# A change to a kernel

A Trainium2 kernel in Tile. Each change is traced through the code before it is run; then its result is given, and at the end why.

## The inputs

From the reference program:

~~~python
D_MODEL = 1024
BATCH = 1
SEQ = 512
DEPTH = 1
D_MIX = D_MODEL
D_S5 = D_MIX // 2
S5_GROUP = 16
N_S5_GROUPS = D_S5 // S5_GROUP
S5_STATE = 64
D_GDN = D_MIX - D_S5
GDN_HEAD_DIM = 128
N_GDN_HEADS = D_GDN // GDN_HEAD_DIM
CONV_WIDTH = 4
CHUNK = 64
D_IN = D_S5 + 4 * D_GDN + 2 * N_GDN_HEADS
N_EXPERT_GROUPS = 4
EXPERTS_PER_GROUP = 8
N_EXPERTS = N_EXPERT_GROUPS * EXPERTS_PER_GROUP
TOP_K_IN_GROUP = 2
D_EXPERT = D_MODEL // 4
N_MOD = 6
EPS = 1e-6
DEPTH_2 = 2
N_META = 16
BLOCK = 128
PAD = BLOCK - N_META
D_RNN = D_MODEL
LRU_BLOCKS = 8
LRU_BS = D_RNN // LRU_BLOCKS
LRU_C = 8.0
CONV_A = 4
N_Q_HEADS = 16
N_KV_HEADS = 2
HEAD_DIM = 64
Q_PER_KV = N_Q_HEADS // N_KV_HEADS
WINDOW = 128
Q_DIM = N_Q_HEADS * HEAD_DIM
KV_DIM = N_KV_HEADS * HEAD_DIM
EVEN_IN = 2 * D_RNN + Q_DIM + 2 * KV_DIM
EVEN_MIX = D_RNN + Q_DIM
D_SSM = 2 * D_MODEL
SSD_HEADDIM = 64
SSD_HEADS = D_SSM // SSD_HEADDIM
SSD_GROUPS = 8
SSD_HPG = SSD_HEADS // SSD_GROUPS
SSD_STATE = 128
CONV_C = 4
def setup_inputs(seed=0):
    out = dict(first_inputs(seed))
    for name, value in second_inputs(seed + 1).items():
        if name != "x":
            out[name + "_2"] = value
    return out
def setup_inputs(seed=0):
    import zlib
    import numpy as np
    out = dict(_drawn_inputs(seed))
    spreads = {}
    factors = {'norm1_g': 3.403,
     'lam_re': 64.0,
     'log_step': 101.464,
     's5_b_re': 158.568,
     's5_b_im': 150.832,
     's5_c_re': 167.456,
     's5_c_im': 157.536,
     'w_glu': 2.837,
     'b_glu': 64.0,
     'gdn_norm_g': 3.889,
     'l0_lru_b_a_2': 33.578,
     'l0_lru_b_x_2': 8.0,
     'l0_ffn_conv_b_2': 5.375,
     'l1_ssm_conv_b_2': 7.726,
     'l1_ffn_conv_b_2': 8.0,
     'norm2_g': 6.214,
     'lam_im': 35.304}
    for name, (base, spread) in spreads.items():
        noise = np.random.default_rng([zlib.crc32(name.encode()), seed]).standard_normal(out[name].shape)
        drawn = base * np.exp(spread * noise) if base else spread * noise
        out[name] = jnp.asarray(drawn.astype(out[name].dtype))
    for name, factor in factors.items():
        out[name] = (out[name] * factor).astype(out[name].dtype)
    return out
~~~

## The kernel

This version passes the check below. Parts that the changes do not touch are left out, as marked.

~~~python
from contextlib import ExitStack, contextmanager
import concourse.bass as bass
import concourse.tile as tile
from concourse import mybir
F32 = mybir.dt.float32
F32R = mybir.dt.float32r
BF16 = mybir.dt.bfloat16
I32 = mybir.dt.int32
U32 = mybir.dt.uint32
AF = mybir.ActivationFunctionType
ALU = mybir.AluOpType
AX = mybir.AxisListType
PSUM = bass.MemoryType.PSUM
DRAM = bass.MemoryType.DRAM
EPS = 1e-6
D = 1024
T1 = 512
T2 = 528
NMETA = 16
UNIT = 1024
def f32(ap):
    return ap.bitcast(F32)
class Stream:
    def __init__(self, kb, ra=4, sa=2):
        self.kb, self.ra, self.sa = kb, ra, sa
        self.units = []
# ... lines 27 to 32 stand in the diff
        name, ap, split, width = self.units[self.nd]
        n = ap.shape[-1] if len(ap.shape) == 2 else ap.shape[-1] * ap.shape[-2]
        t = self.kb.wp.tile([128, UNIT], F32, tag="raw", bufs=self.kb.braw, name=f"raw{self.nd}")
        dst = t[:, :n]
        if len(ap.shape) == 3:
            dst = dst.rearrange("p (a b) -> p a b", a=ap.shape[1])
        self.kb.nc.sync.dma_start(dst, ap)
        self.raw[self.nd] = (t, n)
        self.nd += 1
    def _split(self):
        i = self.ns
        name, ap, split, width = self.units[i]
        t, n = self.raw.pop(i)
        nc = self.kb.nc
        if split:
            hi = self.kb.wp.tile([128, UNIT], F32R, tag="whi", bufs=self.kb.bw, name=f"whi{i}")
# ... lines 49 to 55 stand in the diff
        self.ns += 1
    def ensure(self, i):
        last = len(self.units) - 1
        while self.nd <= min(i + self.ra, last):
            self._load()
        if self.stop is not None:
            last = min(last, self.stop - 1)
        while self.ns <= min(i + self.sa, last):
            self._split()
    def take(self, name):
# ... lines 66 to 69 left out
        return self.parts.pop(i)
class PE:
    def __init__(self, tc):
        self.tc, self.fixed, self.last = tc, False, None
    def _add(self, ins):
        if self.fixed:
            if self.last is not None:
# ... lines 77 to 85 left out
    def transpose(self, *a, **k):
        return self._add(self.tc.nc.tensor.transpose(*a, **k))
class KB:
    def __init__(self, tc, ctx, args):
# ... lines 90 to 92 left out
        self.wp = ctx.enter_context(tc.tile_pool(name="wp", bufs=1))
        self.cp = ctx.enter_context(tc.tile_pool(name="cp", bufs=1))
        self.sp = ctx.enter_context(tc.tile_pool(name="sp", bufs=1))
# ... lines 96 to 120 left out
    def ps(self, tag="acc"):
        return self.pp.tile([128, self.nb, 512], F32, tag=tag, bufs=self.nps[tag], name=self.name("ps"))
    def aux(self):
        return self.ps("aux")
    def bank(self, tag):
        return self.pp.tile([128, 512], F32, tag=tag, bufs=self.nps[tag], name=self.name("pb"))
    def sb(self, shape, dt, tag, bufs):
        return self.sp.tile(shape, dt, tag=tag, bufs=bufs, name=self.name(tag))
    def phase(self, name):
        return self.tc.tile_pool(name=name, bufs=1, reuse_waits="tile")
    def x8(self, dt=F32):
        return self.sb([128, 8, T2], dt, "x8", 4)[:, :, :self.T]
    def row(self, pool, tag, bufs, dt=F32):
        return pool.tile([128, self.T], dt, tag=tag, bufs=bufs, name=self.name(tag))
    def consts(self, vecs, cst):
# ... lines 136 to 140 left out
        self.ident = self.C("ident")
# ... lines 142 to 155 left out
    def mm_step(self, ps, w, xh, xl, j, k, first, last):
        mm = self.pe.matmul
        hi, lo, m = w
        wh, wl = hi[:, j * m:(j + 1) * m], lo[:, j * m:(j + 1) * m]
# ... lines 160 to 165 left out
    def gemm(self, xh, xl, jobs, group=2, fine=False):
        i = 0
        while i < len(jobs):
# ... lines 169 to 198 left out
    def square_into(self, acc, src, first, eng=None):
        nc = self.nc
        if first:
            nc.scalar.activation(acc, src, AF.Square)
            return
        t = self.sb([128, self.T], F32, "sq", 2)
        if len(acc.shape) == 3:
            t = self.hv(t)
        nc.scalar.activation(t, src, AF.Square)
        (eng or nc.vector).tensor_tensor(acc, acc, t, op=ALU.add)
    def rstd(self, acc, n, eps=EPS):
        return self.bcast(*self.rstd_cols(acc, n, eps))
    def rstd_cols(self, acc, n, eps=EPS):
        nc = self.nc
        T = self.T
        starts = list(range(0, T - 127, 128))
        if T % 128:
            starts.append(T - 128)
        m = len(starts)
        ps = self.aux()
        for c, s in enumerate(starts):
            self.pe.matmul(ps[:, 0, c:c + 1], acc[:, s:s + 128], self.C("ones1"), start=True, stop=True)
        ms = self.sb([128, 8], F32, "ms", 2)
        nc.vector.tensor_scalar(ms[:, :m], ps[:, 0, :m], 1.0 / n, eps, op0=ALU.mult, op1=ALU.add)
        return self.rsqrt(ms[:, :m], m), starts
    def rsqrt(self, ms, m):
        nc = self.nc
        r0 = self.sb([128, 32], F32, "r0", 2)[:, :m]
        t = self.sb([128, 32], F32, "r1", 2)[:, :m]
        r = self.sb([128, 32], F32, "r2", 2)[:, :m]
# ... lines 229 to 234 left out
    def bcast(self, r, starts):
        nc = self.nc
        ps = self.aux()
        done = 0
        for c, s in enumerate(starts):
            e = s + 128
            while done < e:
                hi = done // self.H[0][1]
                off = done - hi * self.H[0][1]
                n = min(e - done, self.H[0][1] - off)
                self.pe.matmul(ps[:, hi, off:off + n], r[:, c:c + 1].to_broadcast([128, 128]),
                                 self.ident[:, done - s:done - s + n], start=True, stop=True)
                done += n
        return ps
    def residual(self, y, rps, h, gpre):
        nc = self.nc
        xh, xl = self.x8(F32R), self.x8(F32R)
        acc = self.sb([128, self.T], F32, "acc", 2)
# ... lines 253 to 257 left out
    def prenorm_chunk(self, h, k, gpre, xh, xl, acc):
        nc = self.nc
        g = gpre(k)
        nc.scalar.activation(xh[:, k], h[:, k], AF.Copy, scale=g)
        nc.vector.scalar_tensor_tensor(xl[:, k], h[:, k], g, f32(xh[:, k]), op0=ALU.mult, op1=ALU.subtract)
        self.square_into(acc, h[:, k], k == 0, nc.gpsimd)
    def rstd_sb(self, acc, n):
        rp = self.rstd(acc, n)
        r = self.sb([128, self.T], F32, "rstd", 1)
        self.nc.scalar.activation(self.hv(r), self.pv(rp), AF.Copy)
# ... lines 268 to 282 left out
def ffn(kb, pool, lay, xh, xl, acc, state):
# ... lines 284 to 288 left out
    def conv_in(q, ps):
        x = kb.row(pool, "fx", 2)
        nc.vector.tensor_tensor(kb.hv(x), kb.pv(ps), kb.hv(box["r"]), op=ALU.mult)
        a = kb.row(pool, "fa", 3)
# ... lines 293 to 298 left out
        def f(ps):
            if "r" not in box:
                box["r"] = kb.rstd_sb(acc, D)
            a = conv_in(c, ps)
            nc.scalar.activation(a, a, AF.Gelu_apprx_tanh)
            gcur[c] = a
        return f
    def evac_u(c):
        def f(ps):
            a = conv_in(22 + c, ps)
            g = gcur.pop(c)
            nc.vector.tensor_tensor(a, a, g, op=ALU.mult)
            ah[c] = kb.row(pool, "ah", 12, F32R)
            al[c] = kb.row(pool, "al", 12, F32R)
            nc.scalar.activation(ah[c], a, AF.Copy)
            nc.vector.tensor_tensor(al[c], a, f32(ah[c]), op=ALU.subtract)
# ... lines 315 to 319 left out
    yacc = kb.sb([128, T], F32, "acc", 2)
    kb.psum(3, 1)
    def evac_d(hf, m):
        def f(ps):
            y = box["y"]
            if hf == 0:
                nc.scalar.activation(kb.hv(y[:, m]), kb.pv(ps), AF.Copy)
                return
            nc.vector.tensor_tensor(kb.hv(y[:, m]), kb.pv(ps), kb.hv(y[:, m]), op=ALU.add)
            kb.square_into(yacc, y[:, m], m == 0)
            nc.scalar.activation(y[:, m], y[:, m], AF.Copy, scale=kb.V(f"{lay}_ffn_post_norm", m))
# ... lines 331 to 333 left out
    y = box["y"] = kb.x8()
# ... lines 335 to 355 left out
def exp_small(kb, out, x, n, r, i):
    ts, tt, stt = kb.nc.vector.tensor_scalar, kb.nc.vector.tensor_tensor, kb.nc.vector.scalar_tensor_tensor
    ts(r, x, 88.0, -87.3, op0=ALU.min, op1=ALU.max)
    ts(n, r, 1.4426950408889634, MAGIC, op0=ALU.mult, op1=ALU.add)
    ts(n, n, MAGIC, None, op0=ALU.subtract)
# ... lines 361 to 365 left out
        tt(out, out, r, op=ALU.mult)
# ... lines 367 to 370 left out
    tt(out, out, i.bitcast(F32), op=ALU.mult)
    ts(n, x, -87.3, None, op0=ALU.is_ge)
    tt(out, out, n, op=ALU.mult)
GELU_C = 0.7978845608028654
def gelu2(kb, out, x, t):
    nc = kb.nc
    nc.scalar.activation(t, x, AF.Square)
# ... lines 378 to 402 left out
def l0_mixer(kb, pool, xh, xl, acc, state):
# ... lines 404 to 407 left out
    def lru(dt=F32):
        return kb.row(pool, "lru", 14, dt)
    def pt(shape, tag, bufs, dt=F32):
        return pool.tile(shape, dt, tag=tag, bufs=bufs, name=kb.name(tag))
# ... lines 412 to 436 left out
        def f(ps):
            if j % 4 == 0:
                load_wax(j // 4)
            x = kb.row(pool, "tx", 2)
            scaled(ps, x)
            c = kb.row(pool, "tc", 2)
            cw = lambda t: kb.V("l0_lru_conv_w", t * 8 + j)
            nc.scalar.activation(c, x, AF.Identity, bias=kb.V("l0_lru_conv_b", j), scale=cw(3))
            for s in (1, 2, 3):
                nc.vector.scalar_tensor_tensor(c[:, s:], x[:, :-s], cw(3 - s), c[:, s:], op0=ALU.mult, op1=ALU.add)
            if j % 2 == 0:
                R2[j // 2] = pt([128, 2, T], "S", 3)
            r = R2[j // 2][:, j % 2]
            mn = kb.row(pool, "tm", 1)
            U[j] = lru()
            for w, b in ((0, "l0_lru_b_a"), (1, "l0_lru_b_x")):
                for t0, n in kb.H:
                    p = kb.bank("g")[:, :n]
                    t = slice(t0, t0 + n)
                    nc.tensor.matmul(p, wax[w][:, 128 * (j % 4):128 * (j % 4) + 128], c[:, t], start=True, stop=True)
                    if w == 0:
                        nc.scalar.activation(mn[:, t], p, AF.Relu, bias=nb[:, j:j + 1], scale=-1.0)
                        nc.scalar.activation(r[:, t], p, AF.Abs, bias=kb.V(b, j))
                    else:
                        nc.scalar.activation(U[j][:, t], p, AF.Tanh, bias=hb[:, j:j + 1], scale=0.5)
            nc.scalar.activation(r, r, AF.Tanh, scale=0.5)
            nc.scalar.activation(mn, mn, AF.Exp, scale=-1.0)
            nc.vector.scalar_tensor_tensor(r, r, 1.0, mn, op0=ALU.add, op1=ALU.mult)
            nc.vector.scalar_tensor_tensor(U[j], U[j], 1.0, c, op0=ALU.add, op1=ALU.mult)
        return f
    def recurrence(js):
        A = {}
        R = R2[js[0] // 2]
# ... lines 470 to 477 left out
        nc.scalar.activation(R, R, AF.Sqrt, scale=0.25)
# ... lines 479 to 487 left out
        nc.vector.tensor_tensor(lo, src, f32(hi), op=ALU.subtract)
# ... lines 489 to 498 left out
        def f(ps):
            x = kb.row(pool, "tx", 2)
            scaled(ps, x)
            hilo(qh[:, j], ql[:, j], x)
# ... lines 503 to 512 left out
        ps = [kb.bank("t") for _ in range(2)]
# ... lines 514 to 536 left out
        ps = kb.bank("t").rearrange("p (a b) -> p a b", a=2)
# ... lines 538 to 548 left out
    def attention_block(i):
        t0, n = QB[i]
        lo = max(NMETA, t0 - 128)
# ... lines 552 to 564 left out
        ps = kb.bank("t")
# ... lines 566 to 572 left out
    def softmax(blk, kv, j0):
        t0, n, nk, kk, kc, ch, vh, vl, dist = blk
        S = pt([128, 4, 248], "S", 3)
# ... lines 576 to 615 left out
    def attention():
        todo = None
        for i in range(len(QB)):
            blk = attention_block(i)
            for kv in range(2):
                for j0 in (0, 4):
                    S = softmax(blk, kv, j0)
                    if todo:
                        values(*todo)
                    todo = (blk, kv, j0, S)
# ... lines 626 to 629 left out
        def f(ps):
            x, q = kb.row(pool, "tx", 2), kb.row(pool, "tc", 2)
            scaled(ps, x)
            gelu2(kb, x, x, q)
            nc.vector.scalar_tensor_tensor(U[j], x, 0.5, U[j], op0=ALU.mult, op1=ALU.mult)
        return f
    kb.psum(2, 1, g=2)
# ... lines 637 to 642 left out
    kb.psum(2, 0, s=2, t=2)
    attention_meta()
    yacc = kb.sb([128, T], F32, "acc", 2)
    y = {}
    def evac_oa(m):
        def f(ps):
            y[m] = lru()
            nc.scalar.activation(kb.hv(y[m]), kb.pv(ps), AF.Copy)
        return f
    def evac_ob(m):
        def f(ps):
            nc.vector.tensor_tensor(kb.hv(y[m]), kb.pv(ps), kb.hv(y[m]), op=ALU.add)
            kb.square_into(yacc, y[m], m == 0)
            nc.scalar.activation(y[m], y[m], AF.Copy, scale=kb.V("l0_mix_post_norm", m))
# ... lines 657 to 689 left out
def l1_mixer(kb, pool, dram, xh, xl, acc, state):
    nc = kb.nc
    kb.psum(2, 1, s=2)
    T = kb.T
    box = {}
    def pt(shape, tag, bufs, dt=F32):
        return pool.tile(shape, dt, tag=tag, bufs=bufs, name=kb.name(tag))
    def row():
        return kb.row(pool, "row", 12)
    def scaled(ps, dst, m=128):
# ... lines 700 to 712 left out
        d, t1, t2, t3, sp, cs = r
# ... lines 714 to 724 left out
        nc.vector.tensor_tensor(t2, t2, sp, op=ALU.mult)
# ... lines 726 to 735 left out
    R = {}
    def evac_conv(key, q):
        def f(ps):
            x = kb.row(pool, "tx", 2)
            scaled(ps, x)
            c = row()
            cw = lambda t: kb.V("l1_ssm_conv_w", t * 32 + q)
            nc.scalar.activation(c, x, AF.Identity, bias=kb.V("l1_ssm_conv_b", q), scale=cw(3))
            for s in (1, 2, 3):
                nc.vector.scalar_tensor_tensor(c[:, s:], x[:, :-s], cw(3 - s), c[:, s:], op0=ALU.mult, op1=ALU.add)
            nc.scalar.activation(c, c, AF.Silu)
            R[key] = c
        return f
    def evac_z(q):
        def f(ps):
            c = row()
            scaled(ps, c)
            nc.scalar.activation(c, c, AF.Silu)
            R["z", q] = c
# ... lines 755 to 786 left out
    Y = [kb.x8() for _ in range(2)]
    def ssd(g):
        B, C = R.pop(("B", g)), R.pop(("C", g))
        xs = [R.pop(("x", 2 * g + i)) for i in range(2)]
        ps = kb.bank("s").rearrange("p (c n) -> p c n", c=4)
# ... lines 792 to 797 left out
        ps = kb.aux().rearrange("p a b -> p (a b)")[:, 84:84 + T]
# ... lines 799 to 814 left out
        nc.vector.tensor_tensor(v(xw[:, 0]), v(p0[:, :256]), cols_[:, 1, 0, h4, None].to_broadcast([128, 4, 64]),
                                op=ALU.mult)
        for i in range(2):
            p1 = kb.bank("s").rearrange("p (c n) -> p c n", c=4)
            for c in range(1, 5):
                t0, n = CK[c]
                nc.tensor.transpose(p1[:n, c - 1], xs[i][:, t0:t0 + n], kb.ident)
# ... lines 822 to 824 left out
            nc.vector.tensor_tensor(v4(xd[:L1, 1:, f]), v4(p1[:L1]),
                                    cols_[:L1, 0, 1:, h2, None].to_broadcast([L1, 4, 2, 64]), op=ALU.mult)
            nc.vector.tensor_tensor(v4(xw[:L1, 1:, f]), v4(p1[:L1, :3]),
                                    cols_[:L1, 1, 1:4, h2, None].to_broadcast([L1, 3, 2, 64]), op=ALU.mult)
        pv = pt([128, 4, 256], "pv", 1)
        cd = P.pop(("cd", g))
        for c2 in range(2):
            ps = kb.bank("s")
            for c in (2 * c2, 2 * c2 + 1):
# ... lines 834 to 836 left out
                if c == 0:
                    nc.scalar.activation(pv[:, 0], st, AF.Copy)
                    continue
                nc.vector.tensor_tensor(v(pv[:, c]), v(pv[:, c - 1]), cd[:, :, c - 1:c].to_broadcast([128, 4, 64]),
                                        op=ALU.mult)
                nc.vector.tensor_tensor(pv[:, c], st, pv[:, c], op=ALU.add)
        gacc = kb.sb([128, T], F32, "acc", 2)
        ys = []
        for i in range(2):
            d = P.pop(("d", g, i))
            for n, w in ((L0, slice(0, L0)), (L1, slice(L0, T))):
                nc.vector.tensor_tensor(d[:n, :, w], d[:n, :, w],
                                        cbm[:n, None, w].to_broadcast([n, 2, w.stop - w.start]), op=ALU.mult)
# ... lines 850 to 860 left out
            t, e = kb.row(pool, "ty", 2), P.pop(("e", g, i))
            y = Y[g // 4][:, q % 8]
            ys.append(y)
# ... lines 864 to 866 left out
            nc.vector.tensor_tensor(y, y, R.pop(("z", q)), op=ALU.mult)
# ... lines 868 to 878 left out
    yacc = kb.sb([128, T], F32, "acc", 2)
    y = {}
    def split(u, hi, lo):
        for k in range(8):
            q = 8 * u + k
            g = kb.V("l1_gate_norm", q)
            src = Y[u][:, k]
            nc.scalar.activation(hi(k), src, AF.Copy, scale=g)
            nc.vector.scalar_tensor_tensor(lo(k), src, g, f32(hi(k)), op0=ALU.mult, op1=ALU.subtract)
    def evac_o(u, m):
        def f(ps):
            if u == 0:
                y[m] = row()
                nc.scalar.activation(kb.hv(y[m]), kb.pv(ps), AF.Copy)
                return
            nc.vector.tensor_tensor(kb.hv(y[m]), kb.pv(ps), kb.hv(y[m]), op=ALU.add)
            kb.square_into(yacc, y[m], m == 0)
            nc.scalar.activation(y[m], y[m], AF.Copy, scale=kb.V("l1_mix_post_norm", m))
        return f
    for u in range(2):
        hi8 = kb.x8(F32R)
        if u == 0:
            lo8 = kb.x8(F32R)
            lo = lambda k, t=lo8: t[:, k]
        else:
            two = [pt([128, 2, T], tag, n, F32R) for tag, n in (("dec", 3), ("dec", 3), ("dec", 3), ("bc", 2))]
            lo = lambda k: two[k // 2][:, k % 2]
        hi = lambda k, t=hi8: t[:, k]
        split(u, hi, lo)
        yield from kb.gemm(hi, lo, [([(f"l1o{u}{m}", 8)], evac_o(u, m)) for m in range(8)], group=1)
# ... lines 909 to 911 left out
def ada_plan(S, a, b, k):
    for hf in range(2):
        S.plan(f"ada{b}{k}{hf}", a["w_ada"][b, k, hf], split=False)
class Ada:
    def __init__(self, kb, cs, mod):
        self.kb, self.cs, self.mod = kb, cs, mod
        self.ps = None
    def step(self, b, k):
        kb, nc = self.kb, self.kb.nc
# ... lines 921 to 928 left out
    def finish(self, b):
        kb, nc, ps = self.kb, self.kb.nc, self.ps
        rows = kb.sb([128, 512], F32, "acc", 2)
        nc.gpsimd.memset(rows, 0.0)
        for r in range(4):
# ... lines 934 to 936 left out
            else:
                nc.scalar.activation(rows[s], ps[s], AF.Copy)
        pt = kb.bank("ada")
        for i in range(4):
            kb.pe.transpose(pt[:, 128 * i:128 * i + 128], rows[:, 128 * i:128 * i + 128], kb.ident)
# ... lines 942 to 945 left out
def modulated(kb, xs, k, s, sh, xh, xl, dst):
    nc = kb.nc
    nc.vector.tensor_scalar(dst, xs, s, sh, op0=ALU.mult, op1=ALU.add)
    nc.scalar.activation(xh[:, k], dst, AF.Copy)
    nc.vector.tensor_tensor(xl[:, k], dst, f32(xh[:, k]), op=ALU.subtract)
class S5:
    def __init__(self, kb, pool, dram, big, tab):
        self.kb, self.pool, self.dram, self.nc = kb, pool, dram, kb.nc
# ... lines 954 to 957 left out
    def pt(self, shape, tag, bufs, dt=F32):
        return self.pool.tile(shape, dt, tag=tag, bufs=bufs, name=self.kb.name(tag))
    def cmul(self, o, a, b, t):
        tt = self.nc.vector.tensor_tensor
        tt(t[0], a[0], b[0], op=ALU.mult)
        tt(t[1], a[1], b[1], op=ALU.mult)
        tt(o[0], t[0], t[1], op=ALU.subtract)
        tt(t[0], a[0], b[1], op=ALU.mult)
        tt(t[1], a[1], b[0], op=ALU.mult)
        tt(o[1], t[0], t[1], op=ALU.add)
    def params(self):
        kb, nc, pt = self.kb, self.nc, self.pt
# ... lines 970 to 977 left out
        tt, ts, stt = nc.vector.tensor_tensor, nc.vector.tensor_scalar, nc.vector.scalar_tensor_tensor
        ei = pt([128, 32], "s5i", 1, I32)
        exp_small(kb, st, ls, t0, t1, ei)
        tt(ar, lr, st, op=ALU.mult)
        tt(ai, li, st, op=ALU.mult)
        exp_small(kb, mag, ar, t0, t1, ei)
        tt(rho, mag, mag, op=ALU.mult)
        tt(rho, rho, rho, op=ALU.mult)
        tt(rho, rho, rho, op=ALU.mult)
        import math
        ts(n, ai, 1.0 / (2 * math.pi), MAGIC, op0=ALU.mult, op1=ALU.add)
        ts(n, n, MAGIC, None, op0=ALU.subtract)
        c1 = 6.28125
        c2 = math.floor((2 * math.pi - c1) * 2 ** 20) / 2 ** 20
        c3 = 2 * math.pi - c1 - c2
        for cc in (c1, c2, c3):
# ... lines 994 to 997 left out
        tt(t0, t0, t0, op=ALU.mult)
# ... lines 999 to 1005 left out
        for k in (1, 2, 4):
            tmp = [big[i][:, :32 * k].rearrange("p (j g) -> p j g", g=32) for i in range(2)]
            bc = lambda ap: ap[:, None].to_broadcast([128, k, 32])
            self.cmul((P[:, 0, 8 - 2 * k:8 - k], P[:, 1, 8 - 2 * k:8 - k]), (P[:, 0, 8 - k:8], P[:, 1, 8 - k:8]),
                      (bc(P[:, 0, 8 - k]), bc(P[:, 1, 8 - k])), tmp)
        tt(t0, lr, lr, op=ALU.mult)
        tt(t1, li, li, op=ALU.mult)
        tt(t0, t0, t1, op=ALU.add)
# ... lines 1014 to 1019 left out
        for k in (1, 2, 4):
            tmp = [big[i][:, :32 * k].rearrange("p (j g) -> p j g", g=32) for i in range(2)]
            bc = lambda ap: ap[:, None].to_broadcast([128, k, 32])
# ... lines 1023 to 1040 left out
        while k < 64:
            tmp = [big[i][:, :32 * k].rearrange("p (g j) -> p g j", g=32) for i in range(2)]
            bc = lambda ap: ap[:, :, None].to_broadcast([128, 32, k])
# ... lines 1044 to 1047 left out
        sg = kb.c1("sgn")
# ... lines 1049 to 1062 left out
        tt(self.Dm, v[:, :, None].to_broadcast([16, 32, 16]),
           kb.ident[:16, None, :16].to_broadcast([16, 32, 16]), op=ALU.mult)
    def matrices(self, e):
        kb, nc, pt = self.kb, self.nc, self.pt
# ... lines 1067 to 1069 left out
        tt = nc.vector.tensor_tensor
        def build(dst, tmp, f, n, i0, i1):
            bf = lambda x: x[:, :n, g].rearrange("p j g -> p g j")[..., None].to_broadcast([128, 4, n, 16])
            bm = lambda x: m[:, x][:, :, None].to_broadcast([128, 4, n, 16])
# ... lines 1074 to 1081 left out
        ps = kb.bank("s").rearrange("p (g m) -> p g m", g=4)
        for i in range(4):
            nc.tensor.transpose(ps[:, i], BT[:, i].rearrange("p s h -> p (s h)"), kb.ident)
        B = pt([128, 4, 128], "s5B", 1)
        nc.scalar.activation(B, ps, AF.Copy)
        ps = kb.bank("s").rearrange("p (g m) -> p g m", g=4)
# ... lines 1088 to 1100 left out
    def inputs(self, q, ps):
        nc, pt = self.nc, self.pt
        u = pt([128, 8, 64], "s5u", 1)
        nc.scalar.activation(u, ps[:, 0].rearrange("p (b s) -> p s b", s=8), AF.Copy)
# ... lines 1105 to 1108 left out
    def states(self, e, r, M):
        kb, nc, pt = self.kb, self.nc, self.pt
        B, G, T = M
        g = slice(4 * e, 4 * e + 4)
        tt = nc.vector.tensor_tensor
        c, s = self.c[:, g], self.s[:, g]
        v4 = lambda ap: ap.rearrange("p (g b) -> p g b", g=4)
        perm = kb.c1("perm")
        ps = kb.bank("s")
# ... lines 1118 to 1120 left out
        nc.scalar.activation(V, ps[:, :256], AF.Copy)
        ps = kb.bank("s")
        nc.tensor.matmul(ps[:, :256], perm, V, start=True, stop=True)
        tt(v4(W), v4(ps[:, :256]), s, op=ALU.mult)
        tt(v4(V), v4(V), c, op=ALU.mult)
        tt(V, V, W, op=ALU.add)
        for i in range(4):
            nc.vector.tensor_tensor_scan(V[:, 64 * i:64 * i + 64],
                                         self.rho[:, 4 * e + i:4 * e + i + 1].to_broadcast([128, 64]),
                                         V[:, 64 * i:64 * i + 64], 0.0, op0=ALU.mult, op1=ALU.add)
        ps = kb.bank("s")
# ... lines 1132 to 1135 left out
        tt(v4(V), v4(V), c, op=ALU.mult)
        tt(x[:, :, 1:], v4(V), v4(W), op=ALU.subtract)
        return x
    def outputs(self, q, e, r, x, M):
        kb, nc, pt = self.kb, self.nc, self.pt
        B, G, T = M
        ps = kb.bank("s")
# ... lines 1143 to 1149 left out
    def row(self, q, r):
        nc, pt, kb = self.nc, self.pt, self.kb
        for e in (2 * q, 2 * q + 1):
            M = self.matrices(e)
            re = r[:, 4 * (e % 2):4 * (e % 2) + 4]
            self.outputs(q, e, re, self.states(e, re, M), M)
        y = self.Y[:, q].rearrange("p (t b) -> p t b", t=8)
        nc.scalar.dma_start(y, self.yd[q].rearrange("t h g b -> (h g) t b"))
        flat = self.Y[:, q]
        gelu2(kb, flat, flat, pt([128, 512], "s5g", 1))
        return flat
    def glu(self, ys):
        kb, nc, pt = self.kb, self.nc, self.pt
        z = kb.x8(F32R)
        zh, zl = ([z[:, 4 * i + q] for q in range(4)] for i in range(2))
        for q, y in enumerate(ys):
            nc.vector.tensor_scalar(y, y, 0.5, None, op0=ALU.mult)
            nc.scalar.activation(zh[q], y, AF.Copy)
            nc.vector.tensor_tensor(zl[q], y, f32(zh[q]), op=ALU.subtract)
        def evac(m):
            def f(ps):
                t = pt([128, 512], "s5g", 1)
                nc.scalar.activation(t, ps[:, 0], AF.Sigmoid, bias=kb.V("b_glu", m))
                nc.vector.tensor_tensor(t, ys[m], t, op=ALU.mult)
                nc.scalar.activation(ys[m].rearrange("p (b t) -> p t b", t=8)[:, ::-1], t.rearrange("p (t b) -> p t b", t=8),
                                     AF.Copy)
            return f
        yield from kb.gemm(lambda k: zh[k], lambda k: zl[k], [([(f"glu{m}", 4)], evac(m)) for m in range(4)], group=1,
                           fine=True)
class GDN:
    def __init__(self, kb, pool, out):
        self.kb, self.pool, self.nc, self.out = kb, pool, kb.nc, out
# ... lines 1182 to 1192 stand in the diff
        self.col = pt([128, 5, 4, 4], "gcol", 1)
        t = pt([128, 5, 4, 4], "gtmp", 1)
        x, sp, t1, t2, t3 = (t[:, i] for i in range(5))
# ... lines 1196 to 1205 stand in the diff
        kb.pe.matmul(flat(p[:, 1]), kb.C("ones1").to_broadcast([128, 128]), flat(x), start=True, stop=True)
        g = self.col[:, 0]
        nc.vector.tensor_copy(g, p[:, 0])
        tt(t1, p[:, 1], g, op=ALU.subtract)
        nc.scalar.activation(self.col[:, 2], t1, AF.Exp)
        nc.scalar.activation(self.col[:, 4], p[:, 1], AF.Exp)
# ... lines 1212 to 1217 stand in the diff
            c = self.pt([128, 512], "gc", 4)
            p = ps[:, 0]
            cw = lambda t: kb.V("conv_w", t * 12 + q)
            with kb.tc.high_priority():
                nc.scalar.activation(c, p, AF.Copy, scale=cw(3))
                for s in (1, 2, 3):
                    nc.vector.scalar_tensor_tensor(c[:, s:], p[:, :-s], cw(3 - s), c[:, s:], op0=ALU.mult, op1=ALU.add)
            nc.scalar.activation(c, c, AF.Silu)
            self.R[key] = c
        return f
    def gate_z(self, h):
        def f(ps):
            z = self.pt([128, 512], "gz", 2)
            self.nc.scalar.activation(z, ps[:, 0], AF.Silu)
            self.R["z", h] = z
        return f
    def head(self, h):
        kb, nc, pt = self.kb, self.nc, self.pt
        tt = nc.vector.tensor_tensor
        c4 = lambda ap: ap.rearrange("p (c t) -> p c t", c=4)
        bank = lambda: c4(kb.bank("g"))
# ... lines 1239 to 1281 stand in the diff
                kb.pe.transpose(ps[:, c], v[:, c], kb.ident)
# ... lines 1283 to 1293 stand in the diff
            for c in range(4):
                kb.pe.matmul(ps[:, c], k[:, c], q[:, c], start=True, stop=True)
# ... lines 1296 to 1304 stand in the diff
                    kb.pe.transpose(ps[:, c], Lm[:, c], kb.ident)
                else:
                    kb.pe.matmul(ps[:, c], Lm[:, c], T[:, c], start=True, stop=True)
            W = row("gT", 2) if T is None else row("gW")
            tt(W, I4, ps, op=ALU.subtract)
# ... lines 1310 to 1318 stand in the diff
            if m < 128:
                p0 = bank()
                for c in range(4):
                    kb.pe.matmul(p0[:, c], TT[:, c], W[:, c], start=True, stop=True)
                T = row("gT", 2)
# ... lines 1324 to 1339 stand in the diff
            pv = kb.bank("g")[:, :256]
            kb.pe.matmul(pv[:, :128], TT[:, c], vb[:, c], start=True, stop=c == 0)
            if c:
# ... lines 1343 to 1349 stand in the diff
            if c < 3:
                kb.pe.matmul(pv[:, 128:], kt[:, c], vn, start=True, stop=True)
                S1 = pt([128, 128], "gS", 2)
                if c:
                    nc.vector.scalar_tensor_tensor(S1, S, cl(4)[:, c:c + 1], pv[:, 128:], op0=ALU.mult, op1=ALU.add)
# ... lines 1355 to 1372 stand in the diff
        ada_plan(S, a, 0, k)
    for j, (n, x) in enumerate(MIX1):
        if n == "ab":
            S.plan("ab", a["w_ab"], width=36)
# ... lines 1377 to 1382 left out
    for m in range(8):
        S.plan(f"o1{m}", a["w_out"][m])
def mixer1(kb, pool, dram, mod, state):
    nc, a = kb.nc, kb.a
# ... lines 1387 to 1398 stand in the diff
    for k in range(8):
        ada.step(0, k)
    acc = kb.sb([128, kb.T], F32, "acc", 2)
    for k in range(8):
# ... lines 1403 to 1408 left out
    xh, xl = kb.x8(F32R), kb.x8(F32R)
# ... lines 1410 to 1413 left out
    with kb.later(3000):
        s5 = S5(kb, pool, dram, big, kb.sb([128, 8, T2], F32, "x8", 4))
    Y = s5.Y = state["Y"] = kb.x8()
    gdn = GDN(kb, pool, lambda h: Y[:, 4 + h])
    ys = {}
    def s5_row(h):
        def f(ps):
            r = s5.inputs(h, ps)
            with kb.later(3000):
                ys[h] = s5.row(h, r)
        return f
# ... lines 1425 to 1431 stand in the diff
                f = s5_row(h)
# ... lines 1433 to 1452 stand in the diff
        j += 1
    for done in s5.glu([ys[q] for q in range(4)]):
        step()
    while step():
# ... lines 1457 to 1459 left out
def out1(kb, mod, state):
    nc = kb.nc
    Y = state["Y"]
    yh, yl = kb.x8(F32R), kb.x8(F32R)
    for k in range(8):
        nc.scalar.activation(yh[:, k], Y[:, k], AF.Copy)
        nc.vector.tensor_tensor(yl[:, k], Y[:, k], f32(yh[:, k]), op=ALU.subtract)
    state["hA"] = kb.sb([128, 8, T2], F32, "x8", 4)
    h = state["h"] = state["hA"][:, :, NMETA:]
    nc.scalar.dma_start(h, kb.a["x"])
    acc = state["acc"] = kb.sb([128, kb.T], F32, "acc", 2)
    def evac(m):
        def f(ps):
            nc.vector.scalar_tensor_tensor(h[:, m], ps[:, 0], mod[:, 16 + m:17 + m], h[:, m], op0=ALU.mult, op1=ALU.add)
            kb.square_into(acc, h[:, m], m == 0)
# ... lines 1475 to 1477 left out
def moe(kb, pool, mod, state):
    nc, a, tc = kb.nc, kb.a, kb.tc
    tt, ts, stt = nc.vector.tensor_tensor, nc.vector.tensor_scalar, nc.vector.scalar_tensor_tensor
    kb.psum(2, 2, g=1, u=2, t=1)
    def pt(shape, tag, bufs=1, dt=F32):
        return pool.tile(shape, dt, tag=tag, bufs=bufs, name=kb.name(tag))
# ... lines 1484 to 1491 left out
    def load(n):
        while pos[0] < min(n, len(order)):
# ... lines 1494 to 1498 left out
    h, acc = state["h"], state["acc"]
    rps = kb.rstd(acc, D)
    m = kb.x8()
# ... lines 1502 to 1509 left out
    mh, ml = (flat(kb.sb([128, 8, T2], F32R, "x8", 4)) for _ in range(2))
    for c in range(4):
        for hf in range(2):
            ps = kb.ps()[:, 0]
            for k in range(4):
                nc.tensor.transpose(ps[:, 128 * k:128 * k + 128], m[:, 4 * hf + k, 128 * c:128 * c + 128], kb.ident)
            w = slice(512 * hf, 512 * hf + 512)
            nc.scalar.activation(mh[:, c, w], ps, AF.Copy)
            tt(ml[:, c, w], ps, f32(mh[:, c, w]), op=ALU.subtract)
    lr = pt([128, 512], "PT0")[:36]
    nc.scalar.activation(lr, pr[:36, 0], AF.Copy)
    ps = kb.bank("g")[:, :144].rearrange("p (c e) -> p c e", c=4)
    for c in range(4):
        nc.tensor.transpose(ps[:, c], lr[:, 128 * c:128 * c + 128], kb.ident[:36, :36])
    lg = pt([128, 4, 36], "lg")
    nc.vector.tensor_copy(lg, ps)
    def first(o, x, top, rev, n):
        t = pt([128, 4], "fm", 2)
        tt(o, x, top[:, :, None].to_broadcast([128, 4, n]), op=ALU.is_equal)
        tt(o, o, rev[:, None].to_broadcast([128, 4, n]), op=ALU.mult)
        nc.vector.tensor_reduce(t, o, axis=AX.X, op=ALU.max)
        tt(o, rev[:, None].to_broadcast([128, 4, n]), t[:, :, None].to_broadcast([128, 4, n]), op=ALU.is_equal)
    gl, el = lg[:, :, :4], lg[:, :, 4:].rearrange("p c (g e) -> p c g e", g=4)
    gm, gs, v1, v2, w0, w1, t4 = (pt([128, 4], f"r4{i}") for i in range(7))
# ... lines 1534 to 1536 left out
    tt(ge, gl, gm[:, :, None].to_broadcast([128, 4, 4]), op=ALU.subtract)
# ... lines 1538 to 1540 left out
    tt(se, el, og[..., None].to_broadcast([128, 4, 4, 8]), op=ALU.mult)
    sel, o1, o2 = (pt([128, 4, 8], f"r8{i}") for i in range(3))
    nc.vector.tensor_reduce(sel, se.rearrange("p c g e -> p c e g"), axis=AX.X, op=ALU.add)
    nc.vector.tensor_reduce(v1, sel, axis=AX.X, op=ALU.max)
    first(o1, sel, v1, C("rev"), 8)
    stt(sel, o1, -1e30, sel, op0=ALU.mult, op1=ALU.add)
    nc.vector.tensor_reduce(v2, sel, axis=AX.X, op=ALU.max)
    first(o2, sel, v2, C("rev"), 8)
    tt(w1, v2, v1, op=ALU.subtract)
    nc.scalar.activation(w1, w1, AF.Exp)
    ts(t4, w1, 1.0, None, op0=ALU.add)
    tt(t4, t4, gs, op=ALU.mult)
    nc.vector.reciprocal(w0, t4)
    tt(w1, w1, w0, op=ALU.mult)
    OO = [pt([128, 4, 4, 8], f"OO{i}") for i in range(2)]
    for o, oe in zip(OO, (o1, o2)):
        tt(o, og[..., None].to_broadcast([128, 4, 4, 8]), oe[:, :, None].to_broadcast([128, 4, 4, 8]), op=ALU.mult)
    OO = [o.rearrange("p c g e -> p c (g e)") for o in OO]
    Ob = pt([128, 4, 32], "Ob", 1, BF16)
    tt(Ob, OO[0], OO[1], op=ALU.add)
# ... lines 1561 to 1563 left out
    ps = kb.bank("g")[:, :160].rearrange("p (c e) -> p c e", c=5)
# ... lines 1565 to 1571 left out
    tt(code, ps[:, :4], C("e512")[:, None].to_broadcast([128, 4, 32]), op=ALU.add)
# ... lines 1573 to 1576 left out
        tt(OO[i], OO[i], code, op=ALU.mult)
        nc.vector.tensor_reduce(sl[:, i], OO[i], axis=AX.X, op=ALU.add)
    rows = []
    for x, (src, tag) in enumerate(((sl[:, 0], "sq"), (sl[:, 1], "sq"), (w0, "acc"), (w1, "acc"))):
        rp = kb.bcast(src, [0, 128, 256, 384])
        r = kb.sb([128, 512], F32, tag, 2)
        nc.scalar.activation(r, rp[:, 0], AF.Copy)
        rows.append(r)
# ... lines 1585 to 1587 left out
    nc.vector.tensor_tensor_scan(cum, kb.C("ones1").to_broadcast([128, 32]), cum, 0.0, op0=ALU.mult, op1=ALU.add)
    sj = pt([128, 8, 8], "sj")
    tt(sj, sl.rearrange("p i c -> p (i c)")[:, None].to_broadcast([128, 8, 8]),
       C("j2048")[:, :, None].to_broadcast([128, 8, 8]), op=ALU.subtract)
    macc = m
    def gather(io, s, n):
# ... lines 1594 to 1600 left out
        for k0 in range(0, 8, per):
            ps = kb.bank("g").rearrange("p (k s) -> p k s", k=per)
            for k in range(per):
                f = slice(128 * (k0 + k), 128 * (k0 + k) + 128)
# ... lines 1605 to 1607 left out
            for i, o in enumerate(out):
                nc.scalar.activation(o[:, k0:k0 + per], ps[:, :, 128 * i:128 * i + 128], AF.Copy)
        return out
    def pair(xs, w, pc):
        ps = kb.bank("u")
# ... lines 1613 to 1628 left out
        for f in range(2):
            nc.tensor.transpose(p2[:, f], g[:, 128 * f:128 * f + 128], kb.ident)
        gt = pt([128, 2, 128], "actT", 2)
        nc.scalar.activation(gt, p2, AF.Copy)
        yh, yl = (kb.wp.tile([128, 1024], F32R, tag=t, bufs=kb.bw, name=kb.name(t)) for t in ("whi", "wlo"))
        for n in range(2):
# ... lines 1635 to 1640 left out
            nc.scalar.activation(yh[:, o], py, AF.Copy, scale=ws[:, 0:1])
            stt(yl[:, o], py, ws[:, 0:1], f32(yh[:, o]), op0=ALU.mult, op1=ALU.subtract)
        return yh, yl, PT
    def combine(parts, first):
        for f in range(8):
# ... lines 1646 to 1649 left out
            if first:
                nc.scalar.activation(macc[:, f], ps, AF.Copy)
# ... lines 1652 to 1656 left out
    for p in range(16):
        j = p // 2
        w = []
        for e in (2 * p, 2 * p + 1):
            w.append([W.pop((e, u)) for u in range(6)])
        parts.append(pair(xs[j][p % 2], w, C("pcol")[:, p:p + 1]))
# ... lines 1663 to 1669 left out
    def items(cnt, wtag, bufs):
# ... lines 1671 to 1675 left out
        for x in range(2):
            e, pv, ba = (s[:, x, i:i + 1] for i in range(3))
            if x:
                c1 = pt([128, 1], "itc", 2)
                ts(c1, cnt, 1.0, None, op0=ALU.add)
                cnt = c1
# ... lines 1682 to 1685 left out
            tt(pv, cnt, pv, op=ALU.subtract)
# ... lines 1687 to 1707 left out
    for i in range(NX // 2):
        c = pt([128, 1], "cn", 2)
        nc.vector.memset(c, 2.0 * i)
        parts.append(items(c, "ew", ring))
# ... lines 1712 to 1724 left out
def block1_end(kb, mod, state):
# ... lines 1726 to 1728 left out
    acc = kb.sb([128, kb.T], F32, "acc", 2)
# ... lines 1730 to 1737 left out
    xh, xl = kb.x8(F32R), kb.x8(F32R)
    acc = kb.sb([128, kb.T], F32, "acc", 2)
# ... lines 1740 to 1742 left out
def network(tc, a):
    with ExitStack() as ctx:
        kb = KB(tc, ctx, a)
# ... lines 1746 to 1749 left out
        S = kb.S
# ... lines 1751 to 1768 left out
        xh, xl, acc = block1_end(kb, mod, st)
# ... lines 1770 to 1774 left out
        def reload(d):
            h = kb.x8()
# ... lines 1777 to 1800 left out
def _vec_specs():
    s = []
    for l in ("l0", "l1"):
        for n in ("mix_pre_norm", "mix_post_norm", "ffn_pre_norm", "ffn_post_norm"):
            s.append((f"{l}_{n}", 8))
# ... lines 1806 to 1812 left out
def _layout():
# ... lines 1814 to 1819 left out
    for n, w in (("ident", 128), ("tri", 128), ("ones1", 1), ("mhalf", 32), ("mbias", 32), ("dist0", 120), ("dist1", 224),
# ... lines 1821 to 1843 left out
def pack(np, inp):
# ... lines 1845 to 1848 left out
        elif n in ("c", "norm1_g", "norm2_g", "normf_g", "b_ada", "conv_w", "b_glu", "gdn_norm_g"):
# ... lines 1850 to 1853 left out
        elif n in ("l1_dt_bias", "l1_a_log"):
# ... lines 1855 to 1867 left out
    for i in range(3):
        t0, n = QB[i]
        lo = max(NMETA, t0 - 128)
# ... lines 1871 to 1891 left out
    c1 = np.zeros((128, C1W), np.float32)
    for i, m in enumerate(LV):
        same = p[:, None] // m == p[None] // m
# ... lines 1895 to 1926 left out
    ab = np.zeros((D, 36), np.float32)
# ... lines 1928 to 1966 left out
~~~

## The check

Each version is built for the chip and then run in the instruction-level simulator with its race detector on. The run must end, and the outputs must be finite and agree with the reference within bounds. A version can fail by a data race, a semaphore race, a deadlock, NaN or inf, wrong values, a read of memory that it has not written, or a refusal by the build. The simulator fills memory that was never written with NaN and refuses most reads of bytes that still belong to an earlier tile. Tile gives a tile its slot at its first write; tiles of one tag take their slots in the order in which the code first writes them, while other ready work may be reordered; a deadlock over slots is found when the kernel is built.

## Change 1, to the kernel above

~~~diff
--- before.py
+++ after.py
@@ -27,6 +27,7 @@
         self.pos = self.nd = self.ns = 0
         self.raw, self.parts = {}, {}
         self.stop = None
+        self.lo = kb.nc.gpsimd
     def plan(self, name, ap, split=True, width=128):
         self.units.append((name, ap, split, width))
     def _load(self):
@@ -49,7 +50,7 @@
             lo = self.kb.wp.tile([128, UNIT], F32R, tag="wlo", bufs=self.kb.bw, name=f"wlo{i}")
             with self.kb.tc.high_priority():
                 nc.scalar.activation(hi[:, :n], t[:, :n], AF.Copy)
-                nc.vector.tensor_tensor(lo[:, :n], t[:, :n], f32(hi[:, :n]), op=ALU.subtract)
+                self.lo.tensor_tensor(lo[:, :n], t[:, :n], f32(hi[:, :n]), op=ALU.subtract)
             self.parts[i] = (hi, lo, width)
         else:
             self.parts[i] = (t, None, width)
@@ -1182,11 +1183,13 @@
         self.R = {}
     def pt(self, shape, tag, bufs, dt=F32):
         return self.pool.tile(shape, dt, tag=tag, bufs=bufs, name=self.kb.name(tag))
-    def gates(self, ps):
+    def take_gates(self, ps):
+        self.ab = self.pt([128, 512], "gE", 1)[:36]
+        self.nc.scalar.activation(self.ab, ps[:36, 0], AF.Copy)
+    def gates(self):
         kb, nc, pt = self.kb, self.nc, self.pt
         tt = nc.vector.tensor_tensor
-        ab = pt([128, 512], "gE", 1)[:36]
-        nc.scalar.activation(ab, ps[:36, 0], AF.Copy)
+        ab = self.ab
         p = kb.bank("g")[:, :144].rearrange("p (c x) -> p c x", c=4)
         for c in range(4):
             kb.pe.transpose(p[:, c], ab[:, 128 * c:128 * c + 128], kb.ident[:36, :36])
@@ -1196,10 +1199,12 @@
         hb = lambda n: kb.V(n, 0, 4)[:, None].to_broadcast([128, 4, 4])
         tt(x, p[:, :, :4], hb("dt_bias"), op=ALU.add)
         nc.scalar.activation(t3, p[:, :, 32:36], AF.Tanh, scale=0.5)
+        yield 0
         nc.vector.tensor_scalar(self.col[:, 1], t3, 0.5, 0.5, op0=ALU.mult, op1=ALU.add)
         softplus(kb, sp, x, t1, t2, t3)
         nc.scalar.activation(t1, hb("a_log"), AF.Exp)
         nc.vector.scalar_tensor_tensor(x, sp, -1.0, t1, op0=ALU.mult, op1=ALU.mult)
+        yield 26
         p = kb.bank("g")[:, :32].rearrange("p (a c h) -> p a c h", a=2, c=4)
         flat = lambda ap: ap.rearrange("p c h -> p (c h)")
         kb.pe.matmul(flat(p[:, 0]), kb.C("tri"), flat(x), start=True, stop=True)
@@ -1212,6 +1217,7 @@
         t = self.col[:, 3]
         nc.scalar.activation(t, g, AF.Exp)
         tt(t, t, self.col[:, 1], op=ALU.mult)
+        yield 2
     def conv(self, key, q):
         kb, nc = self.kb, self.nc
         def f(ps):
@@ -1239,43 +1245,43 @@
         row = lambda tag, bufs=1: c4(pt([128, 512], tag, bufs))
         cl = lambda i: self.col[:, i, :, h]
         colb = lambda i: self.col[:, i, :, h, None].to_broadcast([128, 4, 128])
-        k, q, v, z = (self.R.pop((n, h)) for n in "kqvz")
+        k = self.R.pop(("k", h))
         starts = [0, 128, 256, 384]
-        sq = {}
-        for n, x in (("k", k), ("q", q)):
-            sq[n] = kb.sb([128, 512], F32, "sq", 2)
-            nc.scalar.activation(sq[n], x, AF.Square)
-        rk = kb.rstd_cols(sq["k"], 1.0)
-        yield
+        def square(x):
+            t = kb.sb([128, 512], F32, "sq", 2)
+            nc.scalar.activation(t, x, AF.Square)
+            return t
+        rk = kb.rstd_cols(square(k), 1.0)
+        yield 1
         gb = c4(kb.bcast(cl(0), starts)[:, 0])
-        E, Eb, eb = row("gE"), row("gEb"), row("geb")
+        E, eb = row("gE"), row("geb")
         for c in range(4):
             nc.vector.tensor_scalar(E[:, c], gb[:, c], cl(0)[:, c:c + 1], 0.0, op0=ALU.subtract, op1=ALU.min)
         nc.scalar.activation(E, E, AF.Exp)
         nc.scalar.activation(eb, gb, AF.Exp)
         tt(E, E, kb.C("tri")[:, None].to_broadcast([128, 4, 128]), op=ALU.mult)
-        yield
+        yield 1
         tt(k, k, kb.bcast(*rk)[:, 0], op=ALU.mult)
-        yield
-        rq = kb.rstd_cols(sq["q"], 1.0 / 128, 128 * EPS)
-        yield
+        yield 1
         bb = c4(kb.bcast(cl(1), starts)[:, 0])
-        tt(Eb, E, bb, op=ALU.mult)
-        k, q, v = c4(k), c4(q), c4(v)
-        yield
+        L = row("gL")
+        tt(L, E, bb, op=ALU.mult)
+        k = c4(k)
+        yield 1
         ps = bank()
         for c in range(4):
             kb.pe.matmul(ps[:, c], k[:, c], k[:, c], start=True, stop=True)
-        L = row("gL")
-        tt(L, ps, Eb, op=ALU.mult)
-        yield
+        tt(L, ps, L, op=ALU.mult)
+        yield 1
         I4 = kb.ident[:, None].to_broadcast([128, 4, 128])
         T = TT = None
         todo = []
+        q, v = (c4(self.R.pop((n, h))) for n in "qv")
+        kt, QK = row("gkt"), row("gQK")
+        vb, kg, qd = v, k, q
         def f():
-            tt(q, q, c4(kb.bcast(*rq)[:, 0]), op=ALU.mult)
+            self.rq = kb.rstd_cols(square(q.rearrange("p c t -> p (c t)")), 1.0 / 128, 128 * EPS)
         todo.append(f)
-        vb, kg, kt, QK, qd = (row(n) for n in ("gvb", "gkg", "gkt", "gQK", "gqd"))
         def f():
             ps = bank()
             for c in range(4):
@@ -1283,11 +1289,7 @@
             tt(vb, ps, colb(1), op=ALU.mult)
         todo.append(f)
         def f():
-            ps = bank()
-            for c in range(4):
-                kb.pe.transpose(ps[:, c], k[:, c], kb.ident)
-            tt(kg, ps, colb(3), op=ALU.mult)
-            tt(kt, ps, colb(2), op=ALU.mult)
+            tt(q, q, c4(kb.bcast(*self.rq)[:, 0]), op=ALU.mult)
         todo.append(f)
         def f():
             ps = bank()
@@ -1296,9 +1298,16 @@
             tt(QK, ps, E, op=ALU.mult)
             nc.gpsimd.tensor_tensor(qd, q, eb, op=ALU.mult)
         todo.append(f)
+        def f():
+            ps = bank()
+            for c in range(4):
+                kb.pe.transpose(ps[:, c], k[:, c], kb.ident)
+            tt(kt, ps, colb(2), op=ALU.mult)
+            tt(kg, ps, colb(3), op=ALU.mult)
+        todo.append(f)
         for lv, m in enumerate(LV):
             Lm = row("gLm", 2)
-            tt(Lm, L, kb.c1("lm", lv)[:, None].to_broadcast([128, 4, 128]), op=ALU.mult)
+            nc.gpsimd.tensor_tensor(Lm, L, kb.c1("lm", lv)[:, None].to_broadcast([128, 4, 128]), op=ALU.mult)
             ps = bank()
             for c in range(4):
                 if T is None:
@@ -1310,9 +1319,9 @@
             if T is None:
                 T, TT = W, row("gTT", 2)
                 tt(TT, I4, Lm, op=ALU.subtract)
-                yield
+                yield 1
                 continue
-            yield
+            yield 2
             p1 = bank()
             for c in range(4):
                 kb.pe.matmul(p1[:, c], W[:, c], TT[:, c], start=True, stop=True)
@@ -1324,16 +1333,18 @@
                 nc.vector.tensor_copy(T, p0)
             TT = row("gTT", 2)
             nc.scalar.activation(TT, p1, AF.Copy)
-            yield
+            yield 1
             if todo:
                 todo.pop(0)()
-                yield
+                yield 1
+            else:
+                yield 1
         ps = bank()
         for c in range(4):
             kb.pe.matmul(ps[:, c], kg[:, c], TT[:, c], start=True, stop=True)
         kc = row("gkc")
         nc.scalar.activation(kc, ps, AF.Copy, scale=-1.0)
-        yield
+        yield 1
         S = None
         po = bank()
         for c in range(4):
@@ -1343,7 +1354,7 @@
                 kb.pe.matmul(pv[:, :128], kc[:, c], S, start=False, stop=True)
             vn = pt([128, 128], "gvn", 2)
             nc.scalar.activation(vn, pv[:, :128], AF.Copy)
-            yield
+            yield 1
             kb.pe.matmul(po[:, c], vn, QK[:, c], start=True, stop=c == 0)
             if c:
                 kb.pe.matmul(po[:, c], S, qd[:, c], start=False, stop=True)
@@ -1355,18 +1366,19 @@
                 else:
                     nc.vector.tensor_copy(S1, pv[:, 128:])
                 S = S1
-            yield
-        o = self.out(h)
+            yield 1
+        o, z = self.out(h), self.R.pop(("z", h))
         nc.scalar.activation(c4(o), po, AF.Copy)
         a = kb.sb([128, 512], F32, "sq", 2)
         nc.scalar.activation(a, o, AF.Square)
         r = kb.rstd_cols(a, 128)
-        yield
+        yield 1
         rp = kb.bcast(*r)
         nc.vector.scalar_tensor_tensor(o, o, kb.V("gdn_norm_g"), rp[:, 0], op0=ALU.mult, op1=ALU.mult)
         tt(o, o, z, op=ALU.mult)
-        yield
-MIX1 = [("ab", 0)] + [(n, h) for h in range(4) for n in "kqvzu"]
+        yield 1
+MIX1 = [(x[:-1], int(x[-1])) for x in
+        "ab0 k0 q0 v0 u0 z0 k1 q1 v1 u1 z1 k2 q2 v2 u2 u3 z2 k3 q3 v3 z3".split()]
 def mix1_plan(S, a):
     w = a["w_in"]
     for k in range(8):
@@ -1387,12 +1399,12 @@
     kb.psum(2, 2, g=2, s=1, ada=1)
     def pt(shape, tag, bufs, dt=F32):
         return pool.tile(shape, dt, tag=tag, bufs=bufs, name=kb.name(tag))
+    x = kb.x8()
+    for k in range(8):
+        nc.scalar.dma_start(x[:, k], a["x"][:, k])
     c1 = pt([128, C1W], "c1", 1)
     nc.scalar.dma_start(c1, a["c1"])
     kb.c1 = lambda n, i=0: c1[:, C1[n] + 128 * i:C1[n] + 128 * i + (1 if n == "sgn" else 128)]
-    x = kb.x8()
-    for k in range(8):
-        nc.scalar.dma_start(x[:, k], a["x"][:, k])
     cs = pt([128, 8], "cs", 1)
     nc.scalar.activation(cs, kb.V("c", 0, 8), AF.Silu)
     ada = Ada(kb, cs, mod)
@@ -1425,7 +1437,7 @@
     def jobs():
         for n, h in MIX1:
             if n == "ab":
-                f = gdn.gates
+                f = gdn.take_gates
             elif n == "z":
                 f = gdn.gate_z(h)
             elif n == "u":
@@ -1433,20 +1445,25 @@
             else:
                 f = gdn.conv((n, h), {"q": 0, "k": 4, "v": 8}[n] + h)
             yield [(n if n == "ab" else f"{n}{h}", 8)], f
-    heads = []
+    heads, wait = [], [0]
     def step():
-        while heads:
-            if next(heads[0], True) is None:
-                return True
-            heads.pop(0)
-        return False
+        wait[0] -= 1
+        while heads and wait[0] <= 0:
+            n = next(heads[0], None)
+            if n is None:
+                heads.pop(0)
+            else:
+                wait[0] = n
+        return bool(heads)
     j = 0
     kb.pe.fix(True)
     for done in kb.gemm(*X, list(jobs()), group=2, fine=True):
         if not done:
             step()
             continue
-        if MIX1[j][0] == "z":
+        if MIX1[j][0] == "ab":
+            heads.append(gdn.gates())
+        elif MIX1[j][0] == "v":
             heads.append(gdn.head(MIX1[j][1]))
         if 3 <= j < 19:
             ada.step(1 + (j - 3) // 8, (j - 3) % 8)
~~~

### Trace

1. The diff in order.
- `Stream.__init__`/`_split`: the `lo` subtract moves from VectorE to `nc.gpsimd`. Tags `raw`, `whi`, `wlo`.
- `take_gates`/`gates`: the `gE` copy stays in the evacuation; the rest is a generator yielding 0, 26, 2.
- `head`: pops `k` first, `q`, `v` later and `z` last. Tags `gEb`, `gvb`, `gkg`, `gqd` go; `vb, kg, qd = v, k, q`. `L` is computed in place.
- `todo` is reordered; `Lm` moves to GpSimd; yields carry weights.
- `MIX1` is reordered; x DMAs precede `c1`; `step` counts weights; heads are appended at `v`, gates at `ab`.

2. Is GpSimd legal for `self.lo.tensor_tensor(lo, t, f32(hi))`? All three are `wp` tiles in SBUF. The Trainium skill's PSUM page forbids GpSimd only PSUM operands, and none is here. `kb.nc` must exist when Stream is built; that line is left out. For `Lm`, the inputs `L` and `c1` are both in SBUF. `L` is written by VectorE and read by GpSimd, a tracked dependency. This closes.

3. `gE` has one slot. `self.ab` is written at the ab evacuation and last read by the four transposes in the first gates segment. `E = row("gE")` is first written in head 0, which sits behind gates in `heads`. The transposes are therefore emitted earlier, and the slot passes cleanly. In gates, `x` and `t3` read the first `p` before `yield 0`, so that bank is not held across the 26 steps.

4. Are the in-place aliases right in value? `vb`: transposes of `v` go to PSUM, then `tt(vb, ps, colb(1))` overwrites `v`, which has no later raw reader. `q`: squared in todo 0, scaled in todo 2, used with `k` for QK in todo 3 before `qd` overwrites it. `k`: the QK matmul is todo 3 and the transposes for `kt`/`kg` are todo 4, so `k` is raw until then. `kt` and `kg` both read `ps`. `tt(L, E, bb)` then `tt(L, ps, L)` equals the old product. Values hold.

5. Do the `sq` tiles hold? `square(k)` is consumed by `rstd_cols` at once, and `square(q)` likewise in todo 0. `self.rq` is set in todo 0 and read in todo 2. Two slots suffice.

6. What do the aliases do to the lifetimes of `gc`? The conv evacuation still reads `c = self.pt([128, 512], "gc", 4)`: four slots. Before, `v` died at its transposes, `k` at the kg/kt transposes, and `q` after QK and qd. Now `k` lives until `kb.pe.matmul(ps[:, c], kg[:, c], TT[:, c])` for `kc`. `v` lives until `vb[:, c]` with c=3, and `q` until `qd[:, 3]`. Slots: k0, q0, v0, k1 fill all four. q1's first write needs the release of k0, at the earliest at head 0's `kc` matmul.

7. Where is that matmul in PE order? `kb.pe.fix(True)` is called before the gemm and `_add` tracks `self.last`, so what is issued through `kb.pe` follows code order on the PE. Head weights: 5 yields up to L; the first level 1; each later level 2+1+1 = 4. The levels include 128; with doublings 2 to 128 there are seven, so 5+1+24 = 30 before `kc`. The four chunks end near 39, the whole head at 41. (`LV` itself is left out.)

8. How many steps fit in a group of two jobs? The gemm body is left out; `fine` gives calls with `done` false, and jobs carry 8 k-slices, which suggests 8 per job, 16 per group. The passing version offers a bound: there q1 is evacuated one group after head 0 was appended, and the first release (v0, todo 1) came at about the 13th yield: 6+1, then 2+1, 2+1. With only 8 steps per group that version would already stick, so 16 fits. The new weights agree: 41 per head against 5 jobs × 8 = 40.

9. Run by hand with 16. Groups: (ab,k0), (q0,v0), (u0,z0), (k1,q1), (v1,u1), (z1,k2). Gates start on group 2's first step and set wait 26; the third segment comes on step 11 of group 3, then 2 more. Head 0 starts on step 13 of group 3: about 4 units by that group's end, 20 by the end of group 4, 36 by the end of group 5. q1's evacuation is emitted at the end of group 4, at unit 20; k0's release is at unit 31, inside group 5.

10. Does PE get to unit 31? `kb.psum(2, 2, g=2, ...)` gives two `acc` tiles. After group 4 they hold k1 and q1. k1 is evacuated into the fourth `gc` slot, which frees one acc tile for v1. u1 needs q1's. q1's evacuation opens with `nc.scalar.activation(c, p, ...)`, the first write of `c`, which waits for a `gc` slot. Even if v1's matmuls all precede u1's, u1 begins at about unit 28, before 31. PE is held at u1's matmul, the `kc` matmul stands behind it in the fixed order, and `kc` is what frees k0. That is a cycle.

11. Could a different slot go free first? q0 and v0 live longer than k0, and k1 waits for head 1. `high_priority` cannot create a slot. If the groups are the pairs of step 9, a second cycle lies behind: v1 needs v0 or q0 released near unit 39, while group 6's matmuls, needing v1's acc tile, start near 36. Only a gemm that yields more often than 16 per group would escape.

12. Remaining places. `gz` has two slots: z0 is released at head 0's end, and z1 arrives in group 6, z2 later; fewer tiles compete. `"ab0"` gives `("ab", 0)`, and plan order follows `MIX1`. The x and c1 DMAs write separate tiles. Space only shrinks.

13. Values, operands and the moved reads hold. The forecast is a deadlock over the `gc` slots: q1's evacuation waits for k0, now kept as `kg`, while PE order puts its last read behind matmuls needing q1's PSUM tile. The remaining doubt is the unprinted yield count in `gemm`.

Verdict before the run: it deadlocks (chance of passing: 14 in 100).

### Result

The version deadlocked.

~~~text
DeadlockException: Deadlock detected!
Tile gc_143_1219 (needed by I-1220, InstActivation from kernel.py::1228) is waiting for a slot of tag 'gc' of pool 'mix1' (bufs=4); all of that tag's slots are held by gc_125_1116, gc_39_619, gc_44_688, gc_46_721.
Tile ps_162_1342 (needed by I-1345, InstMatmult from kernel.py::86) is waiting for a slot of tag 'acc' of pool 'pp_1' (bufs=2); all of that tag's slots are held by ps_126_1134, ps_144_1237.
Tile raw42_1555 (needed by I-1556, InstDMACopy from kernel.py::40) is waiting for a slot of tag 'raw' of pool 'wp' (bufs=3); all of that tag's slots are held by raw38_1238, raw39_1330, raw41_1343.
Tile s5x_209_1531 (needed by I-1532, InstMemset from kernel.py::1135) is waiting for a slot of tag 's5x' of pool 'mix1' (bufs=1); all of that tag's slots are held by s5x_192_1463.
Tile s5G_198_1487 (needed by I-1488, InstTensorTensor from kernel.py::1075) is waiting for a slot of tag 's5G' of pool 'mix1' (bufs=1); all of that tag's slots are held by s5G_181_1419.
Tile s5m_332_2156 (needed by I-2157, InstDMACopy from kernel.py::1070) is waiting for a slot of tag 's5m' of pool 'mix1' (bufs=2); all of that tag's slots are held by s5m_195_1480, s5m_315_2088.
Tile s5BT_317_2091 (needed by I-2092, InstTensorTensor from kernel.py::1075) is waiting for a slot of tag 's5BT' of pool 'mix1' (bufs=1); all of that tag's slots are held by s5BT_197_1483.
Tile x8_508_3011 (needed by I-3013, InstActivation from kernel.py::1168) is waiting for a slot of tag 'x8' of pool 'sp' (bufs=4); all of that tag's slots are held by x8_23_236, x8_24_237, x8_27_264, x8_35_554.
If the tiles on a line above must be live at the same time, raise bufs= for their tag or give some of them another tag.
  line 1979, in kernel: with tile.TileContext(nc, schedule_with_timeline_sim=True) as tc:
~~~

## Trying a fix

Steps 6 to 10 found it: gc_143_1219 is q1's tile, the four holders of tag gc are k0, q0, v0 and k1, and ps_162_1342 is the PSUM tile PE stands at. More gc slots are needed; the four dropped rows pay for them.

~~~diff
--- before.py
+++ after.py
@@ -1222,5 +1222,5 @@
         kb, nc = self.kb, self.nc
         def f(ps):
-            c = self.pt([128, 512], "gc", 4)
+            c = self.pt([128, 512], "gc", 8)
             p = ps[:, 0]
             cw = lambda t: kb.V("conv_w", t * 12 + q)
~~~

With eight slots the first reuse is v2, after head 0's kc matmul even with a late margin; k3, q3 and v3 follow v0, q0 and k1. Four added [128, 512] F32 slots equal the dropped gEb, gvb, gkg and gqd, so space matches the passing kernel. The other waits in the message likely hang on the blocked PE. Remaining risk: a second cycle hidden in gz, raw or the s5 tags, or a fault in the simulated run, which has not yet been reached. Chance of passing: 83 in 100.

The patched version passed the check.

The run confirms that eight `gc` slots cure the deadlock in the check; the patched version was not run on a chip. No hidden cycle over `gz`, `raw` or the `s5` tags showed. The margin before v2 rests on yield counts in the left-out `gemm` and `LV`, so it was a guess. The patch keeps every line of the change but gives up its space saving: four added slots take the 8192 bytes per partition that the four rows freed.

## Why change 1 failed

The rule is the check's: a tile gets its slot at its first write, and tiles of one tag are first written in code order. `"gc", 4` was enough before the change because `gvb`, `gkg` and `gqd` held the results: v0 was free after its transposes, and a conv row did not have to last until the `kc` matmuls or the chunk loop. The change also holds head 0 back behind the `yield 26` of `gates`; no run separates that delay from the longer lives.

On a chip. The build stops while the instructions are being ordered, so no program exists and nothing reaches a chip.

The trace in hindsight. The forecast was right. Steps 6, 7 and 10 decided it: longer lives in four `gc` slots, `kc` after 30 units of yields, and PE order. Step 6 is wrong on one earlier lifetime: before the change `k` was last read by the `QK` matmul, which followed the `kg`/`kt` transposes in `todo`. The new lifetime is still longer, since `kc` comes after all of `todo`.

Step 10's account of the `acc` tiles fits the message. The pairing in step 9, with k1 and q1 in one group and both evacuated at its end, does not fit: ps_126 is numbered after gc_125 and before gc_143, so the code likely makes q1's PSUM tile only after it emits k1's evacuation.

Steps 8 and 9 guess 16 calls per group from the left-out `gemm`; step 7 guesses seven levels from the unprinted `LV`. The result settles the doubt about yields only so far: the `kc` matmul came too late. Step 11's second cycle, which rests on the pairing in step 9, did not get its own run; in the patched version q1 and v1 need no earlier row released.

To carry over. When results are written in place over rotating input rows, recount the live tiles of the input's tag up to the last read of each result, and check whether, in fixed PE order, the freeing matmul comes after one whose PSUM slot needs the next input evacuated.
